# A change to a kernel

A Trainium2 kernel in raw Bass. Each change is traced through the code before it is run; then its result is given, and at the end why.

## The inputs

From the reference program:

~~~python
D_MODEL = 1024
BATCH = 1
SEQ = 256
DEPTH = 2
GRID_W = 64
CTX_LEN = 256
HEAD_DIM = 64
ATTN_SCALE = HEAD_DIM ** -0.5
BLOCK = 128
N_MIX_HEADS = D_MODEL // HEAD_DIM
A_HEADS = N_MIX_HEADS // 2
A_KV_HEADS = A_HEADS // 4
A_WINDOW = 128
B_HEADS = N_MIX_HEADS - A_HEADS
NA_KH_MAX = 8
NA_KW = 16
NA_QCOLS = 16
NA_KCOLS = 32
C_HEADS = D_MODEL // (2 * HEAD_DIM)
C_VDIM = 2 * HEAD_DIM
ROPE_THETA = 10000.0
ROPE_AXIS_DIM = HEAD_DIM // 2
FF_DIM = 256 * math.ceil(8 * D_MODEL / (3 * 256))
N_EXPERTS = 8
TOP_K = 2
EXPERT_FF = 7 * D_MODEL // 2
LN_EPS = 1e-5
N_EVEN = (DEPTH + 1) // 2
N_ODD = DEPTH // 2
DN_ALPHA = (2 * DEPTH) ** 0.25
DN_BETA = (8 * DEPTH) ** -0.25
MASK_VALUE = -1e30
A_Q = A_HEADS * HEAD_DIM
A_KV = A_KV_HEADS * HEAD_DIM
B_W = B_HEADS * HEAD_DIM
AB_SPLITS = [A_Q, A_Q + A_KV, A_Q + 2 * A_KV, A_Q + 2 * A_KV + B_W, A_Q + 2 * A_KV + 2 * B_W]
AB_IN = A_Q + 2 * A_KV + 3 * B_W
AB_OUT = A_Q + B_W
C_QK = C_HEADS * 2 * HEAD_DIM
~~~

The reference program's inputs, by name, type and shape:

~~~text
x: float32 [1, 256, 1024]
c: float32 [1, 1024]
ctx: float32 [1, 256, 1024]
c_ctx: float32 [1024]
w_mod: float32 [2, 1024, 6144]
b_mod: float32 [2, 6144]
ln_g: float32 [2, 2, 1024]
ln_b: float32 [2, 2, 1024]
w_in_ab: float32 [1, 1024, 2304]
w_out_ab: float32 [1, 1024, 1024]
sink_a: float32 [1, 8]
rpb_b: float32 [1, 8, 15, 31]
w_in_c: float32 [1, 1024, 3072]
w_out_c: float32 [1, 1024, 1024]
lam_c: float32 [1, 4, 64]
subln_c: float32 [1, 128]
w_ffn_up: float32 [1, 1024, 5632]
w_ffn_down: float32 [1, 2816, 1024]
w_router: float32 [1, 1024, 8]
w_exp_up: float32 [1, 8, 1024, 7168]
w_exp_down: float32 [1, 8, 3584, 1024]
~~~

## The kernel

This version passes the check below. Parts that the changes do not touch are left out, as marked.

~~~python
import math
from contextlib import ExitStack
import numpy as np
import concourse.bass as bass
from concourse import mybir
F32 = mybir.dt.float32
F32R = mybir.dt.float32r
U32 = mybir.dt.uint32
I32 = mybir.dt.int32
ALU = mybir.AluOpType
ACT = mybir.ActivationFunctionType
AX = mybir.AxisListType
P = 128
D = 1024
KT = D // P
SEQ = 256
CTX = 256
BLK = 4
TOK = BLK * P
DEPTH = 2
HD = 64
GRID_W = 64
# ... lines 23 to 27 left out
KH_MAX = 8
NKW = 16
# ... lines 30 to 35 stand in the diff
EPS = 1e-5
ALPHA = (2 * DEPTH) ** 0.25
SCALE = HD ** -0.5
MASK = -1e30 / SCALE
LAM_INIT = 0.8 - 0.6 * math.exp(-0.3)
# ... lines 41 to 47 stand in the diff
DR = 2 * ROWS - 1
DC = 2 * NKW - 1
ZL = 2 * GRID_W - 1
C_ID, C_ROT, C_MA, C_MB, C_COS, C_SIN, C_IOTA, C_ADD = 0, 128, 256, 768, 832, 1088, 1344, 1352
C_ALL = 1354
# ... lines 53 to 56 left out
NC = NE * PARTS
# ... lines 58 to 77 left out
    col = (np.arange(P) % GRID_W)[:, None]
# ... lines 79 to 82 left out
    half = HD // 2
# ... lines 84 to 115 left out
def trunk(nc, x, ctx_in, vecs, consts, item_consts, w_mod, ln_g, ln_b, w_in_ab, w_out_ab, sink_a, rpb, w_in_c,
          w_out_c, lam_c, subln, w_up, w_down, w_router, w_eup, w_edown, out):
    ctx = ExitStack()
    with ctx:
        base = 16512
        def sb(name, shape, dt, off):
            return nc.alloc_sbuf_tensor_at(name, shape, dt, offset=base + off)
        def sem(name):
            return ctx.enter_context(nc.semaphore(name))
        K = 1024
        X = sb("X", [P, BLK, D], F32, 0)
        HH = sb("HH", [P, KT, TOK], F32R, 16 * K)
        HL = sb("HL", [P, KT, TOK], F32R, 32 * K)
        ROWS_AT = sb("ROWS_AT", [P, KT, TOK], F32, 32 * K)
        RAW = sb("RAW", [P, RING, CW], F32, 48 * K)
        WH = sb("WH", [P, 2, CW], F32R, 80 * K)
        WL = sb("WL", [P, 2, CW], F32R, 96 * K)
        CN = sb("CN", [P, C_ALL], F32, 112 * K)
# ... lines 134 to 140 stand in the diff
        LAMP = sb("LAMP", [P, 4 * HD], F32, o); o += 1024
        SUBC = sb("SUBC", [P, 1], F32, o); o += 32
        SM = sb("SM", [P, 384], F32, o); o += 1536
        IDX = sb("IDX", [P, 8], U32, o); o += 32
        R0 = 125 * K
        assert o <= R0, o
        F = sb("F", [P, KT, TOK], F32, R0)
# ... lines 148 to 153 left out
        S = sb("S", [P, 2, 4, 512], F32, R0 + 58 * K)
        PT = sb("PT", [P, 2, 512], F32, R0 + 74 * K)
        PT0 = sb("PT0", [P, 4, 512], F32, R0 + 74 * K)
# ... lines 157 to 166 stand in the diff
        TMP = sb("TMP", [P, 512], F32, R0 + 80 * K)
        WR = sb("WR", [P, KT, NE], F32, R0 + 81 * K + 1024)
# ... lines 169 to 191 left out
        GATE3 = sb("GATE3", [P, D], F32, 16 * K)
        TMP3 = sb("TMP3", [P, 512], F32, 20 * K)
# ... lines 194 to 212 left out
        ACC = [sb(f"ACC{i}", [P, 512], F32, at) for i, at in enumerate((108 * K, 110 * K, R0 + 82624, o))]
# ... lines 214 to 216 left out
        SU = lambda g: SM[:, 32 + (g % 2) * 4:36 + (g % 2) * 4]
# ... lines 218 to 224 left out
        ST6 = SM[:, 96:144].rearrange("p (b s) -> p b s", b=4)
        MV = SM[:, 144:152].rearrange("p (b s) -> p b s", b=4)
        SV = SM[:, 152:156]
        SQ = SM[:, 156:160]
        RS = SM[:, 160:164]
        NMR = SM[:, 164:168]
# ... lines 231 to 242 left out
        PS = ctx.enter_context(nc.psum_tensor("PS", [P, 8, 512], F32))
        fbias = nc.dram_tensor("bias_rows", [B_HEADS * DR, GRID_W, ZL], F32, kind="Internal").ap()
        ident = CN[:, C_ID:C_ID + P]
        def mod_row(n):
            return ROWS_AT[:, n % 2 * 4:n % 2 * 4 + 4, TOK - P:TOK]
        chunks = []
# ... lines 249 to 253 left out
        for n0 in (0, 256, 512, 768, 1024, 1280, 1536):
# ... lines 255 to 257 left out
        C_OUT0 = len(chunks)
        for nh in range(2):
            for kh in range(2):
                move_chunk(w_out_ab[0], nh * 512, kh)
        C_UP = len(chunks)
        for st in range(FT // 2):
# ... lines 264 to 271 stand in the diff
            stat_chunk(wc, i * 256)
        for nh in range(2):
# ... lines 274 to 276 left out
        for nh in range(2):
            for kh in range(2):
                move_chunk(w_out_c[0], nh * 512, kh)
        C_MOE = len(chunks)
        loads = []
# ... lines 282 to 288 stand in the diff
        assert m_next == DEPTH * N_MOD
        pos = {("mod", m): m for m in range(2 * MOD_PRE)}
        pos.update({key: 2 * MOD_PRE + i for i, key in enumerate(loads)})
        def raw(kind, c):
            return RAW[:, pos[kind, c] % RING, :]
# ... lines 294 to 301 stand in the diff
        s_wr = sem("router_weights_landed")
# ... lines 303 to 305 left out
        s_modused = sem("mod_chunk_used")
# ... lines 307 to 312 stand in the diff
        s_modrow = sem("mod_row_copied")
        s_modcol = sem("mod_columns_in_psum")
        s_modc = sem("mod_columns_ready")
# ... lines 316 to 320 left out
        s_hps = sem("h_transposed")
        s_hf = sem("h_modulated")
        s_hr = sem("h_split")
# ... lines 324 to 326 left out
        s_rope = sem("rope_done")
# ... lines 328 to 346 left out
        s_gate = sem("gate_rows_ready")
        s_lnr = sem("norm_rows_landed")
        s_lnr3 = sem("last_norm_rows_landed")
        s_yps = sem("sublayer_out_in_psum")
        s_yread = sem("sublayer_out_read")
        s_var = sem("variance_ready")
        s_std = sem("deviation_ready")
        s_rs = sem("norm_scale_ready")
        s_xh = sem("normalised_block")
        s_ln = sem("norm_block_done")
        s_up = sem("up_in_psum")
        s_silg = sem("ffn_silu_done")
        s_mul = sem("ffn_product_done")
        s_gh = sem("ffn_hi_ready")
        s_gl = sem("ffn_lo_ready")
        s_dn = sem("ffn_down_chunk_done")
# ... lines 363 to 405 left out
        s_lame = sem("lambda_exp_done")
# ... lines 407 to 413 stand in the diff
        def n_keys(l, b):
            return CTX if l == 0 and b < 2 else TOK
# ... lines 416 to 419 left out
        def turn1_bank(q, half):
            return ((0, 1), (6, 7))[q][half]
        def osb1(q):
# ... lines 423 to 433 stand in the diff
            if g < 2:
# ... lines 435 to 477 left out
        used = []
        t, kh_n, y_n = 0, 0, 0
        for l in range(2):
# ... lines 481 to 484 left out
            for nh in range(2):
                kh_n += 1
                y_n += len(ln_blocks(2 * l))
# ... lines 488 to 494 stand in the diff
            slot = q % MRING
# ... lines 496 to 508 left out
        def count_load(eng):
            eng.wait_ge(s_tab, 1)
# ... lines 511 to 517 stand in the diff
                sp.dma_start(raw("mod", m), w_mod[l, nb, kh]).then_inc(landed("mod", m)[0], 16)
            for c in range(2 * MOD_PRE):
                if c >= RING:
                    sp.wait_ge(s_modused, c - RING + 1)
                load_mod(c)
            order_of = {v: k for k, v in pos.items()}
            for what, c in loads:
                before, cb = order_of[pos[what, c] - RING]
                sp.wait_ge(s_lo if before == "weight" else s_modused, cb + 1)
# ... lines 527 to 552 left out
        def _(gp):
# ... lines 554 to 579 left out
            for p in range(3):
# ... lines 581 to 584 left out
                gp.dma_start(LNR[:, 0, :], ln_g[p // 2, p % 2].partition_broadcast(P)).then_inc(s_lnr, 16)
                gp.dma_start(LNR[:, 1, :], ln_b[p // 2, p % 2].partition_broadcast(P)).then_inc(s_lnr, 16)
# ... lines 587 to 590 left out
        def _(pe):
            mm = nc.tensor.matmul
            def mm3(ps, ah, al, bh, bl, start, stop):
# ... lines 594 to 601 stand in the diff
                    at = (n % NB_MOD * 4 + j) * 2
                    last = mm(PS[:, bank, at:at + 2], mod_row(n)[:, j, :], CN[:, C_ADD:C_ADD + 2],
                              start=True, stop=True)
                return last
            def mod_half(n, kh, bank):
                pe.wait_ge(*landed("mod", 2 * n + kh))
                w = kview("m", raw("mod", 2 * n + kh))
                for k in range(4):
                    last = mm(PS[k * LANE:(k + 1) * LANE, bank, :], ST[:, kh * 4 + k, :], w[:, k, :],
                              start=(kh == 0), stop=(kh == 1))
                last.then_inc(s_modused, 1)
            def mod_rows(n0, n1, bank):
                for n in range(n0, n1):
                    if n - n0 >= 2:
                        pe.wait_ge(s_modrow, n - 1)
                    for kh in range(2):
                        mod_half(n, kh, n % 2)
# ... lines 619 to 628 stand in the diff
            def h_phase(h):
                bs = ln_blocks(h) if h == 3 else (0, 1, 2, 3)
                if h == 0:
                    pe.wait_ge(s_x, 64)
                    pe.wait_ge(s_modc, 1)
                else:
# ... lines 635 to 655 stand in the diff
                return c % 2
            def rope(l, i, tiles):
                for n, tt, j in rope_tiles(l, i):
                    pe.wait_ge(s_qdr, tiles)
                    if n >= 2:
                        pe.wait_ge(s_rope, n - 1)
                    mm(PS[:, 6 + n % 2, 0:SEQ], CN[:, C_ROT:C_ROT + P], tt[:, j, CTX:TOK],
                       start=True, stop=True).then_inc(s_rps, 1)
            def project(l):
# ... lines 665 to 672 left out
                def standing(w, cols, toks):
# ... lines 674 to 680 stand in the diff
                    return fill
                def plain(n0):
# ... lines 683 to 834 left out
                turn_block(1)
# ... lines 836 to 847 stand in the diff
                            tk = slice(b * P, (b + 1) * P)
# ... lines 849 to 852 left out
                            if kh == 1:
                                last.then_inc(s_yps, 1)
                        if kh == 0:
# ... lines 856 to 895 stand in the diff
                pe.wait_ge(s_wr, 16)
                pe.wait_ge(s_cm, 16)
                for i in range(2):
                    for k in range(KT):
                        last = mm(PS[:, i, 0:NE], F[:, k, (2 + i) * P:(3 + i) * P], WR[:, k, :],
# ... lines 901 to 932 left out
            def experts():
# ... lines 934 to 1095 left out
                pe.wait_ge(s_gev, n_it * KT + KT)
                pe.wait_ge(s_y, n_it * 10 + 10)
                gates(3)
                pe.wait_ge(s_gate, 12)
                scatter(0, 6)
                scatter(1, 7)
            h_phase(0)
# ... lines 1103 to 1113 stand in the diff
            h_phase(3)
# ... lines 1115 to 1117 left out
        def _(act):
            fn = nc.scalar.activation
            done = [0]
            def split(upto):
                for c in range(done[0], min(upto, C_MOE)):
# ... lines 1123 to 1129 stand in the diff
                fn(ST[:, :, s], VT[:, 96 + 8 * s:104 + 8 * s], ACT.Silu).then_inc(s_silu, 1)
            def mod_row_out(n, bank):
                act.wait_ge(s_modused, 2 * n + 2)
                fn(mod_row(n), PS[:, bank, :].rearrange("p (j q) -> p j q", j=4), ACT.Copy)\
                    .then_inc(s_modrow, 1)
            for n in range(MOD_PRE):
                mod_row_out(n, n % 2)
            act.wait_ge(s_lam, 1)
# ... lines 1138 to 1146 stand in the diff
                        last = fn(F[:, dt, lo:lo + 256], PS[:, dt % 4, lo:lo + 256], ACT.Identity,
                                  bias=MODC[:, l, seg * 8 + dt, s:s + 1],
                                  scale=MODC[:, l, (seg + 1) * 8 + dt, s:s + 1])
                    last.then_inc(s_hf, 1)
# ... lines 1151 to 1245 left out
            def gates(p):
                n = (0, 4, 8, 10)[p]
                for s in ((0, 1) if p < 2 else (1,)):
# ... lines 1249 to 1274 stand in the diff
                else:
# ... lines 1276 to 1287 stand in the diff
                for j in range(2):
                    act.wait_ge(s_up, 4 * st + j + 1)
                    if st >= 1:
                        act.wait_ge(s_mul, 2 * st - 1 + j)
# ... lines 1292 to 1312 stand in the diff
                act.wait_ge(s_gx, i + 1)
                fn(EV[:, 1:2], EV[:, 0:1], ACT.Exp).then_inc(s_ge, 1)
            act.wait_ge(*used[C_MOE - 1])
            def gathered(i, dt):
                act.wait_ge(s_gat, i * KT + (dt + 1))
                ps = PS[:, 7 if dt % 2 == 0 else 1, 0:SLOTS]
                shift, scale = MODC[:, 1, 24 + dt, 0:1], MODC[:, 1, 32 + dt, 0:1]
# ... lines 1320 to 1429 left out
        def _(dve):
# ... lines 1431 to 1435 left out
            def link(ins):
                ins.then_inc(chain_sem[0], 1)
                chain[0] += 1
                dve.wait_ge(chain_sem[0], term[0] + chain[0])
# ... lines 1440 to 1450 stand in the diff
            prod = SM[:, 240:368].rearrange("p (a c) -> p a c", a=2)
            link(v.tensor_tensor(prod, lp[:, :, 0, :], lp[:, :, 1, :], ALU.mult))
            v.reduce_sum(LT[:, 0:2], prod, AX.X).then_inc(s_lam, 1)
            link(v.tensor_scalar(SUBC[:, :], SUBC[:, :], 1.0 - LAM_INIT, None, ALU.mult))
            for l in range(DEPTH):
                for seg in (1, 4):
                    at = VT[:, l * 48 + seg * 8:l * 48 + seg * 8 + 8]
                    link(v.tensor_scalar(at, at, 1.0, None, ALU.add))
            mod_batches = [0]
            def mod_columns(n0, n1, bank):
                mod_batches[0] += 1
                dve.wait_ge(s_modcol, mod_batches[0])
                l, nb = divmod(n0, NB_MOD)
                nb, ne = nb * 4, (nb + n1 - n0) * 4
                ps = PS[:, bank, nb * 2:ne * 2].rearrange("p (n s) -> p n s", s=2)
                v.tensor_tensor(MODC[:, l, nb:ne, :], ps, VT[:, l * 48 + nb:l * 48 + ne].unsqueeze(2)
                                .to_broadcast([P, ne - nb, 2]), ALU.add).then_inc(s_modc, 1)
# ... lines 1468 to 1471 left out
            def mask_biases():
                dve.wait_ge(s_bl, 16 * ROWS * ROWS)
                for b in range(2):
# ... lines 1475 to 1497 stand in the diff
                dve.wait_ge(s_zero, 1)
                def front(gi, b, g):
                    nk = n_keys(0, b)
# ... lines 1501 to 1555 left out
                for i, (b, g) in enumerate(gs):
# ... lines 1557 to 1560 left out
                    if 1 <= i <= MOD_ATT:
                        n = MOD_PRE + i - 1
                        mod_columns(n, n + 1, 6)
# ... lines 1564 to 1569 stand in the diff
                    for j in range(4):
# ... lines 1571 to 1627 left out
                mean_squares(1)
# ... lines 1629 to 1657 stand in the diff
                dve.wait_ge(*((s_lnr3, 32) if p == 3 else (s_lnr, 32 * (p + 1))))
                for i, b in enumerate(bs):
                    xb = X[:, b, :]
                    dve.wait_ge(s_xh, ln_before[p] + i + 1)
# ... lines 1662 to 1676 stand in the diff
                if l == 0:
# ... lines 1678 to 1680 left out
                c0 = C_OUT0 if l == 0 else C_OUT1
# ... lines 1682 to 1716 stand in the diff
                link(v.tensor_copy(LG, PS[:, i, 0:NE]))
# ... lines 1718 to 1720 left out
                v.tensor_tensor(EV[:, 0:1], M8[:, 1:2], M8[:, 0:1], ALU.subtract).then_inc(s_gx, 1)
# ... lines 1722 to 1893 left out
def kernel(**inputs):
    import concourse.bacc as bacc
# ... lines 1896 to 1902 stand in the diff
    given["consts"] = shape_constants()
# ... lines 1904 to 1906 left out
    for name in INPUTS:
        a = given[name]
        arrays["in_" + name] = a
        args.append(nc.dram_tensor("in_" + name, a.shape, mybir.dt.from_np(a.dtype), kind="ExternalInput").ap())
    args.append(nc.dram_tensor("out_0", (1, SEQ, D), F32, kind="ExternalOutput").ap())
    trunk(nc, *args)
    return run_bass_kernel_spmd(nc, [arrays], core_ids=[0]).results[0]["out_0"]
~~~

## The check

Each version is built for the chip and then run in the instruction-level simulator with its race detector on. The run must end, and the outputs must be finite and agree with the reference within bounds. A version can fail by a data race, a semaphore race, a deadlock, NaN or inf, wrong values, a read of memory that it has not written, or a refusal by the build. The simulator fills memory that was never written with NaN and refuses most reads of bytes that still belong to an earlier tile.

## Change 1, to the kernel above

~~~diff
--- before.py
+++ after.py
@@ -30,6 +30,7 @@
 WINDOW = 128
 FF = 2816
 FT = FF // P
+DU = 1 + (FT - 2) // 4
 NE = 8
 EFF = 3584
 EFT = EFF // P
@@ -41,7 +42,7 @@
 CW = 2048
 NB_MOD = 6 * D // 512
 N_MOD = NB_MOD * 2
-MOD_PRE, MOD_ATT, MOD_GAP = 4, 13, (4, 3)
+MOD_PRE, MOD_ATT, MOD_DOWN = 4, 13, 6
 LANE = 32
 RING = 4
 MRING = 7
@@ -134,7 +135,7 @@
         o = 112 * K + 5440
         assert 4 * C_ALL <= 5440
         ZERO = sb("ZERO", [P, 512], F32, o); o += 2048
-        VT = sb("VT", [P, 112], F32, o); o += 448
+        VT = sb("VT", [P, 160], F32, o); o += 640
         ST = sb("ST", [P, KT, LANE], F32, o); o += 1024
         MODC = sb("MODC", [P, DEPTH, 48, 2], F32, o); o += 768
         SINK = sb("SINK", [P, A_HEADS], F32, o); o += 32
@@ -157,10 +158,11 @@
         OSB = sb("OSB", [P, D], F32, R0 + 78 * K)
         OSBX = sb("OSBX", [P, D], F32, R0 + 52 * K)
         VR = sb("VR", [112, P], F32, R0 + 62 * K)
+        VRN = sb("VRN", [48, P], F32, R0 + 62 * K + 512)
         ZP = sb("ZP", [B_HEADS * DR, ZL + 1], F32, R0 + 64 * K)
         GT = sb("GT", [P, FT, TOK], F32, R0)
-        GH = sb("GH", [P, 2, 2, TOK], F32R, R0 + 44 * K)
-        GL = sb("GL", [P, 2, 2, TOK], F32R, R0 + 52 * K)
+        GH = sb("GH", [P, 2, 4, TOK], F32R, R0 + 44 * K)
+        GL = sb("GL", [P, 2, 4, TOK], F32R, 16 * K)
         T = sb("T", [P, 2, 512], F32, R0 + 60 * K)
         GATE = sb("GATE", [P, 2, D], F32, R0 + 64 * K)
         LNR = sb("LNR", [P, 2, D], F32, R0 + 72 * K)
@@ -264,8 +266,10 @@
             stat_chunk(w_up[0], st * 256)
             stat_chunk(w_up[0], FF + st * 256)
         C_DN = len(chunks)
-        for j in range(FT // 2):
-            chunks.append(("d", w_down[0][j * 256:(j + 1) * 256, :].rearrange("(k p) n -> p k n", p=P)))
+        units = [(nh, u, 2 if u == 0 else 4, 0 if u == 0 else 4 * u - 2) for nh in range(2) for u in range(DU)]
+        for nh, u, nk, k0 in units:
+            rows = w_down[0][k0 * P:(k0 + nk) * P, nh * 512:(nh + 1) * 512]
+            chunks.append(("h" if u == 0 else "m", rows.rearrange("(k p) n -> p k n", p=P)))
         C_IN1 = len(chunks)
         wc = w_in_c[0]
         for i in range(8):
@@ -282,7 +286,7 @@
         m_next = 2 * MOD_PRE
         for c in range(C_MOE):
             loads.append(("weight", c))
-            rows_here = {C_OUT0: MOD_ATT, C_UP: MOD_GAP[0], C_IN1: MOD_GAP[1]}.get(c, 0)
+            rows_here = {C_OUT0: MOD_ATT, C_DN + DU + 2: 1}.get(c, int(C_DN <= c < C_DN + MOD_DOWN))
             for _ in range(2 * rows_here):
                 loads.append(("mod", m_next))
                 m_next += 1
@@ -294,8 +298,10 @@
         def landed(kind, c):
             return s_landed[pos[kind, c] % RING], 16 * (pos[kind, c] // RING + 1)
         def kview(kind, t):
-            k = {"s": 8, "m": 4, "d": 2}[kind]
-            return t.rearrange("p (k n) -> p k n", k=k)
+            k = {"s": 8, "m": 4, "h": 2}[kind]
+            return t[:, 0:CW // 2 if kind == "h" else CW].rearrange("p (k n) -> p k n", k=k)
+        def width(c):
+            return CW // 2 if chunks[c][0] == "h" else CW
         s_const = sem("constants_landed")
         s_x = sem("x_landed")
         s_small = sem("small_inputs_landed")
@@ -307,6 +313,7 @@
         s_hi = sem("weights_hi_ready")
         s_lo = sem("weights_lo_ready")
         s_khalf = sem("first_contraction_half_used")
+        s_fold = sem("norm_rows_folded")
         s_vt = sem("vectors_transposed")
         s_vtc = sem("vectors_copied")
         s_silu = sem("silu_c_ready")
@@ -407,7 +414,7 @@
         s_dve = sem("vector_chain")
         groups = [[(b, g) for b in range(4) for g in range(4)], [(b, g) for b in (2, 3) for g in range(4)]]
         NG0 = len(groups[0])
-        assert MOD_ATT <= NG0 - 3 and MOD_PRE + MOD_ATT + sum(MOD_GAP) == DEPTH * NB_MOD
+        assert MOD_ATT <= NG0 - 3 and MOD_PRE + MOD_ATT + MOD_DOWN + 1 == DEPTH * NB_MOD
         g_base = [0, NG0]
         pt_base = [0, 4 * NG0]
         NPT = 4 * NG0 + 2 * len(groups[1])
@@ -423,11 +430,22 @@
             return OSB if q == 0 else OSBX
         def ln_blocks(p):
             return (0, 1, 2, 3) if p < 2 else (2, 3)
+        h_before = [0, KT, 3 * KT, 5 * KT, 6 * KT]
         ln_before = [0, 4, 8, 10, 12]
         y_read = [0, 8, 16, 20]
         y_before = [0, 8, 8, 12]
         NT0 = 4 + 1 + 4 + 4 + 4 + 4
         NT1 = 8 + 8 + 8
+        def half_place(half, dt):
+            return (0, 4, 1, 5)[dt // 2] + 2 * half, dt % 2 * 2 * P
+        def gate_bank(p, s, half):
+            return (0 if p == 1 else 4) + s * 2 + half
+        def down_hi(i):
+            return GH[:, i % 2, :, :]
+        def down_lo(i):
+            return GH[:, 0, 2:4, :] if i == 0 else GL[:, i % 2, :, :]
+        def y_bank(p, nh, b):
+            return ((1 - nh) if p == 1 else nh) * 4 + b
         def head_of(l, g, j):
             if l == 1:
                 return 2 * g + j // 2, j % 2, 2 * g + j // 2
@@ -488,7 +506,7 @@
                 used += [(s_khalf, kh_n), (s_yps, y_n)]
             if l == 0:
                 used += [(s_up, 2 * i + 2) for i in range(FT)]
-                used += [(s_dn, j + 1 + (j == FT // 2 - 1)) for j in range(FT // 2)]
+                used += [(s_dn, nh * (DU + 3) + u + 1 + 3 * (u == DU - 1)) for nh, u, _, _ in units]
         assert len(used) == C_MOE and t == NT0 + NT1
         block = ctx.enter_context(nc.Block())
         def expert_raw(q):
@@ -511,7 +529,8 @@
             return eng.value_load(TAB[0:1, 0:1], min_val=2, max_val=NE)
         @block.sync
         def _(sp):
-            sp.dma_start(VR[:, :], vecs).then_inc(s_const, 16)
+            sp.dma_start(VR[:, :], vecs[0:112, :]).then_inc(s_const, 16)
+            sp.dma_start(VRN[:, :], vecs[112:160, :]).then_inc(s_const, 16)
             sp.dma_start(CN[:, :], consts).then_inc(s_const, 16)
             def load_mod(m):
                 l, nb, kh = m // N_MOD, m // 2 % NB_MOD, m % 2
@@ -594,8 +613,9 @@
                 mm(ps, ah, bh, start=start, stop=False)
                 mm(ps, ah, bl, start=False, stop=False)
                 return mm(ps, al, bh, start=False, stop=stop)
-            pe.wait_ge(s_const, 32)
-            nc.tensor.transpose(PS[:, 7, 0:112], VR[:, :], CN[0:112, C_ID:C_ID + 112]).then_inc(s_vt, 1)
+            pe.wait_ge(s_const, 48)
+            nc.tensor.transpose(PS[:, 7, 0:112], VR[:, :], CN[0:112, C_ID:C_ID + 112])
+            nc.tensor.transpose(PS[:, 7, 112:160], VRN[:, :], CN[0:48, C_ID:C_ID + 48]).then_inc(s_vt, 1)
             def mod_columns(n, bank):
                 pe.wait_ge(s_modrow, n + 1)
                 for j in range(4):
@@ -619,10 +639,6 @@
                     if n > n0:
                         mod_columns(n - 1, bank)
                 mod_columns(n1 - 1, bank).then_inc(s_modcol, 1)
-            def mod_gap(p):
-                pe.wait_ge(s_yread, 8 * p + 4)
-                n0 = MOD_PRE + MOD_ATT + sum(MOD_GAP[:p])
-                mod_rows(n0, n0 + MOD_GAP[p], 3)
             pe.wait_ge(s_silu, 2)
             pe.wait_ge(s_stz, 1)
             mod_rows(0, MOD_PRE, 2)
@@ -635,21 +651,31 @@
                     pe.wait_ge(s_ln, ln_before[h])
                 for dt in range(KT):
                     if dt >= 4:
-                        pe.wait_ge(s_hf, 8 * h + dt - 3)
-                    if dt == 3 and h in (1, 2):
-                        pe.wait_ge(s_modc, 1 + MOD_ATT + h)
+                        pe.wait_ge(s_hf, h_before[h] + dt - 3)
                     for b in bs:
                         last = nc.tensor.transpose(PS[:, dt % 4, b * P:(b + 1) * P],
                                                    X[:, b, dt * P:(dt + 1) * P], ident)
                     last.then_inc(s_hps, 1)
+            def h_halves(h):
+                for half in range(2):
+                    for j in range(2):
+                        b = 2 * half + j
+                        pe.wait_ge(s_xh, ln_before[h - 1] + b + 1)
+                        if j == 0:
+                            pe.wait_ge(s_yread, y_read[h - 1] + 4 + 2 * half + 2)
+                        for dt in range(KT):
+                            bank, at = half_place(half, dt)
+                            last = nc.tensor.transpose(PS[:, bank, at + j * P:at + (j + 1) * P],
+                                                       X[:, b, dt * P:(dt + 1) * P], ident)
+                            if j == 1:
+                                last.then_inc(s_hps, 1)
             def gates(p):
                 l, seg = p // 2, 2 if p % 2 == 0 else 5
                 for s, st in ((0, 1), (1, 0)) if l == 0 else ((1, 0),):
                     for half in range(2):
                         for j in range(4):
                             col = MODC[:, l, seg * 8 + half * 4 + j, st:st + 1].to_broadcast([P, P])
-                            last = mm(PS[:, 4 + s * 2 + half, j * P:(j + 1) * P], col, ident,
-                                      start=True, stop=True)
+                            last = nc.tensor.transpose(PS[:, gate_bank(p, s, half), j * P:(j + 1) * P], col, ident)
                         last.then_inc(s_gps, 1)
             def split_ready(c):
                 pe.wait_ge(s_lo, c + 1)
@@ -674,7 +700,10 @@
                     def fill(ps):
                         for k in range(KT):
                             if t[0] == t0:
-                                pe.wait_ge(s_hr, 16 * l + k + 1)
+                                if l == 0:
+                                    pe.wait_ge(s_hr, k + 1)
+                                elif k % 2 == 0:
+                                    pe.wait_ge(s_hr, 2 * KT + KT // 2 + k // 2 + 1)
                             last = mm3(ps, cols(WH, w, k), cols(WL, w, k), HH[:, k, toks], HL[:, k, toks],
                                        k == 0, k == KT - 1)
                         return last
@@ -836,12 +865,11 @@
             def project_out(l):
                 c = C_OUT0 if l == 0 else C_OUT1
                 pe.wait_ge(s_otr, 16 if l == 0 else 20)
+                pe.wait_ge(s_modc, 1 + MOD_ATT + 2 * l)
                 gates(2 * l)
                 for nh in range(2):
                     if nh == 1:
                         pe.wait_ge(s_gate, 4 if l == 0 else 10)
-                        if l == 0:
-                            pe.wait_ge(s_modc, 1 + MOD_ATT)
                     for kh in range(2):
                         w = split_ready(c)
                         for b in ln_blocks(2 * l):
@@ -856,40 +884,65 @@
                             last.then_inc(s_khalf, 1)
                         c += 1
             def ffn():
-                pe.wait_ge(s_hf, 16)
-                gates(1)
                 c = C_UP
                 for st in range(FT // 2):
                     if st == 1:
-                        pe.wait_ge(s_gate, 8)
+                        pe.wait_ge(s_hf, h_before[2])
                     if st >= 2:
                         pe.wait_ge(s_mul, 2 * (st - 1))
                     for gu in range(2):
                         w = split_ready(c)
                         for j in range(2):
                             for k in range(KT):
-                                if (st, gu, j) == (0, 0, 0):
-                                    pe.wait_ge(s_hr, 8 + k + 1)
+                                if (st, gu, j) == (0, 0, 0) and k % 2 == 0:
+                                    pe.wait_ge(s_hr, KT + KT // 2 + k // 2 + 1)
+                                    if k == 0:
+                                        pe.wait_ge(s_hf, h_before[1] + KT)
                                 last = mm3(PS[:, st % 2 * 4 + gu * 2 + j, :],
                                            kview("s", WH[:, w, :])[:, k, j * P:(j + 1) * P],
                                            kview("s", WL[:, w, :])[:, k, j * P:(j + 1) * P],
                                            HH[:, k, :], HL[:, k, :], k == 0, k == KT - 1)
                             last.then_inc(s_up, 1)
                         c += 1
-                pe.wait_ge(s_mul, FT)
-                for j in range(FT // 2):
+                pe.wait_ge(s_mul, FT - 2)
+                for i, (nh, u, nk, k0) in enumerate(units):
                     w = split_ready(c)
-                    pe.wait_ge(s_gl, j + 1)
-                    for nh in range(2):
-                        for b in range(BLK):
-                            tk = slice(b * P, (b + 1) * P)
-                            for k in range(2):
-                                last = mm3(PS[:, nh * 4 + b, :], GH[:, j % 2, k, tk], GL[:, j % 2, k, tk],
-                                           kview("d", WH[:, w, :])[:, k, nh * 512:(nh + 1) * 512],
-                                           kview("d", WL[:, w, :])[:, k, nh * 512:(nh + 1) * 512],
-                                           j == 0 and k == 0, j == FT // 2 - 1 and k == 1)
-                        if nh == 1 or j == FT // 2 - 1:
+                    pe.wait_ge(s_gl, i + 1)
+                    if i == DU:
+                        pe.wait_ge(s_gate, 8)
+                        pe.wait_ge(s_modc, 2 + MOD_ATT)
+                    kind = chunks[c][0]
+                    for b in range(BLK):
+                        tk = slice(b * P, (b + 1) * P)
+                        for k in range(nk):
+                            last = mm3(PS[:, y_bank(1, nh, b), :], down_hi(i)[:, k, tk], down_lo(i)[:, k, tk],
+                                       kview(kind, WH[:, w, :])[:, k, :], kview(kind, WL[:, w, :])[:, k, :],
+                                       u == 0 and k == 0, u == DU - 1 and k == nk - 1)
+                        if u == DU - 1:
                             last.then_inc(s_dn, 1)
+                    if u < DU - 1:
+                        last.then_inc(s_dn, 1)
+                    if i == 0:
+                        pe.wait_ge(s_mul, FT)
+                        gates(1)
+                        pe.wait_ge(s_gate, 8)
+                    if i < MOD_DOWN:
+                        n = MOD_PRE + MOD_ATT + i
+                        if i >= 2:
+                            pe.wait_ge(s_modrow, n - 1)
+                        for kh in range(2):
+                            mod_half(n, kh, n % 2)
+                        if i >= 1:
+                            mod_columns(n - 1, 2)
+                        if i == MOD_DOWN - 1:
+                            mod_columns(n, 2).then_inc(s_modcol, 1)
+                    if i == DU + 2:
+                        n = DEPTH * NB_MOD - 1
+                        pe.wait_ge(s_yread, y_read[1] + 2)
+                        for kh in range(2):
+                            mod_half(n, kh, 4)
+                    if i == DU + 3:
+                        mod_columns(n, 5).then_inc(s_modcol, 1)
                     c += 1
             def router():
                 pe.wait_ge(s_hf, 32)
@@ -1103,11 +1156,9 @@
             project(0)
             attention0()
             project_out(0)
-            mod_gap(0)
-            h_phase(1)
+            h_halves(1)
             ffn()
-            mod_gap(1)
-            h_phase(2)
+            h_halves(2)
             project(1)
             attention1()
             project_out(1)
@@ -1123,7 +1174,7 @@
                     act.wait_ge(*landed("weight", c))
                     if c >= 2:
                         act.wait_ge(*used[c - 2])
-                    fn(WH[:, c % 2, :], raw("weight", c), ACT.Copy).then_inc(s_hi, 1)
+                    fn(WH[:, c % 2, 0:width(c)], raw("weight", c)[:, 0:width(c)], ACT.Copy).then_inc(s_hi, 1)
                     done[0] = c + 1
             act.wait_ge(s_vtc, 1)
             for s in range(2):
@@ -1138,9 +1189,9 @@
             fn(LT[:, 2:4], LT[:, 0:2], ACT.Exp).then_inc(s_lame, 1)
             def h_phase(h):
                 l, seg = h // 2, 3 * (h % 2)
-                act.wait_ge(s_modc, {0: 1, 1: 1 + MOD_ATT, 2: 1 + MOD_ATT, 3: 3 + MOD_ATT}[h])
+                act.wait_ge(s_modc, 1 if h == 0 else 3 + MOD_ATT)
                 for dt in range(KT):
-                    act.wait_ge(s_hps, 8 * h + dt + 1)
+                    act.wait_ge(s_hps, h_before[h] + dt + 1)
                     for s, lo in ((1, 0), (0, CTX)):
                         if h == 3 and s == 1:
                             continue
@@ -1249,26 +1300,46 @@
                     for half in range(2):
                         act.wait_ge(s_gps, n + 1)
                         dst = GATE3 if p == 3 else GATE[:, s, :]
-                        fn(dst[:, half * 512:(half + 1) * 512], PS[:, 4 + s * 2 + half, :], ACT.Copy)\
+                        fn(dst[:, half * 512:(half + 1) * 512], PS[:, gate_bank(p, s, half), :], ACT.Copy)\
                             .then_inc(s_gate, 1)
                         n += 1
+            def root_table():
+                fn(SM[:, 247:248], CN[:, C_IOTA:C_IOTA + 1], ACT.Sqrt)
+            def norm_halves(p):
+                h = p + 1
+                l, seg = h // 2, 3 * (h % 2)
+                act.wait_ge(s_fold, 1)
+                def block(b):
+                    act.wait_ge(s_var, 4 * p + b + 1)
+                    fn(SQ[:, b:b + 1], SV[:, b:b + 1], ACT.Sqrt).then_inc(s_std, 1)
+                    act.wait_ge(s_rs, 4 * p + b + 1)
+                    fn(X[:, b, :], X[:, b, :], ACT.Identity, bias=NMR[:, b:b + 1], scale=RS[:, b:b + 1])\
+                        .then_inc(s_xh, 1)
+                def modulate(half, dts):
+                    for dt in dts:
+                        act.wait_ge(s_hps, h_before[h] + half * KT + dt + 1)
+                        bank, at = half_place(half, dt)
+                        fn(F[:, dt, half * CTX:(half + 1) * CTX], PS[:, bank, at:at + CTX], ACT.Identity,
+                           bias=MODC[:, l, seg * 8 + dt, 1 - half:2 - half],
+                           scale=MODC[:, l, (seg + 1) * 8 + dt, 1 - half:2 - half]).then_inc(s_hf, 1)
+                block(0)
+                block(1)
+                block(2)
+                modulate(0, range(0, 4))
+                block(3)
+                modulate(0, range(4, KT))
+                modulate(1, range(KT))
             def norm(p):
-                if p < 2:
-                    n0 = MOD_PRE + MOD_ATT + sum(MOD_GAP[:p])
-                    for n in range(n0, n0 + MOD_GAP[p] - 1):
-                        mod_row_out(n, n % 2)
-                act.wait_ge(s_var, p + 1)
+                act.wait_ge(s_var, 6 + p + 1)
                 n = len(ln_blocks(p))
                 fn(SQ[:, 0:n], SV[:, 0:n], ACT.Sqrt).then_inc(s_std, 1)
-                act.wait_ge(s_rs, p + 1)
+                act.wait_ge(s_rs, 6 + p + 1)
                 for i, b in enumerate(ln_blocks(p)):
                     fn(X[:, b, :], X[:, b, :], ACT.Identity, bias=NMR[:, i:i + 1], scale=RS[:, i:i + 1])\
                         .then_inc(s_xh, 1)
-                if p < 2:
-                    n0 += MOD_GAP[p] - 1
-                    mod_row_out(n0, n0 % 2)
             def mixer(l):
-                h_phase(2 * l)
+                if l == 0:
+                    h_phase(0)
                 project(l)
                 if l == 0:
                     attention0()
@@ -1276,12 +1347,20 @@
                     attention1()
                 gates(2 * l)
                 c0 = C_OUT0 if l == 0 else C_OUT1
+                if l == 0:
+                    root_table()
                 split(c0 + 5)
-                norm(2 * l)
+                if l == 1:
+                    norm(2)
             split(2)
             mixer(0)
-            h_phase(1)
-            gates(1)
+            norm_halves(0)
+            def product_hi(i):
+                nh, u, nk, k0 = units[i]
+                if i >= 2:
+                    act.wait_ge(*used[C_DN + i - 2])
+                act.wait_ge(s_mul, min(k0 + nk, FT))
+                fn(down_hi(i)[:, 0:nk, :], GT[:, k0:k0 + nk, :], ACT.Copy).then_inc(s_gh, 1)
             for st in range(FT // 2):
                 cg = C_UP + 2 * st
                 split(cg + 2)
@@ -1292,21 +1371,23 @@
                     fn(T[:, j, :], PS[:, st % 2 * 4 + j, :], ACT.Silu).then_inc(s_silg, 1)
                     if j == 0:
                         split(cg + 3)
-                if st < FT // 2 - 1:
-                    split(cg + 4)
-            split(C_DN + 2)
-            def product_hi(j):
-                if j >= 2:
-                    act.wait_ge(s_dn, j - 1)
-                act.wait_ge(s_mul, 2 * j + 2)
-                fn(GH[:, j % 2, :, :], GT[:, 2 * j:2 * j + 2, :], ACT.Copy).then_inc(s_gh, 1)
-            product_hi(0)
-            product_hi(1)
-            for j in range(FT // 2):
-                split(min(C_DN + j + 3, C_IN1 + 1))
-                if j + 2 < FT // 2:
-                    product_hi(j + 2)
-            norm(1)
+                split(cg + 4)
+                if st == 3:
+                    for i in range(2):
+                        product_hi(i)
+            for i in range(len(units)):
+                split(min(C_DN + i + 3, C_IN1 + 1))
+                if i == 0:
+                    gates(1)
+                if i < MOD_DOWN:
+                    n = MOD_PRE + MOD_ATT + i
+                    mod_row_out(n, n % 2)
+                if i == DU + 2:
+                    mod_row_out(DEPTH * NB_MOD - 1, 4)
+                if i + 2 < len(units):
+                    product_hi(i + 2)
+            root_table()
+            norm_halves(1)
             mixer(1)
             h_phase(3)
             for i in range(2):
@@ -1440,11 +1521,12 @@
             def split(upto):
                 for c in range(done[0], min(upto, C_MOE)):
                     dve.wait_ge(s_hi, c + 1)
-                    v.tensor_tensor(WL[:, c % 2, :], raw("weight", c), WH[:, c % 2, :].bitcast(F32),
+                    n = width(c)
+                    v.tensor_tensor(WL[:, c % 2, 0:n], raw("weight", c)[:, 0:n], WH[:, c % 2, 0:n].bitcast(F32),
                                     ALU.subtract).then_inc(s_lo, 1)
                     done[0] = c + 1
             dve.wait_ge(s_vt, 1)
-            v.tensor_copy(VT[:, :], PS[:, 7, 0:112]).then_inc(s_vtc, 1)
+            v.tensor_copy(VT[:, :], PS[:, 7, 0:160]).then_inc(s_vtc, 1)
             dve.wait_ge(s_vtc, 1)
             dve.wait_ge(s_small, 48)
             lp = LAMP[:, :].rearrange("p (a b c) -> p a b c", a=2, b=2)
@@ -1475,23 +1557,46 @@
                     rows = BIAS[:, b, :, :].rearrange("p h (r c) -> p (h r) c", r=ROWS)
                     mask = CN[:, C_MB:C_MB + GRID_W].unsqueeze(1).to_broadcast([P, B_HEADS * ROWS, GRID_W])
                     link(v.scalar_tensor_tensor(rows, rows, 1.0 / SCALE, mask, ALU.mult, ALU.add))
+            def fold(l, seg, j):
+                g, b = (VT[:, 112 + 8 * (2 * j + r):120 + 8 * (2 * j + r)].unsqueeze(2).to_broadcast([P, KT, 2])
+                        for r in range(2))
+                shift, scale = (MODC[:, l, 8 * (seg + r):8 * (seg + r + 1), :] for r in range(2))
+                tmp = SM[:, 368:384].rearrange("p (k s) -> p k s", s=2)
+                link(v.tensor_tensor(tmp, scale, b, ALU.mult))
+                link(v.tensor_tensor(shift, shift, tmp, ALU.add))
+                return v.tensor_tensor(scale, scale, g, ALU.mult)
+            def h_halves(h):
+                for half in range(2):
+                    toks = slice(half * CTX, (half + 1) * CTX)
+                    for k in range(0, KT, 2):
+                        dve.wait_ge(s_hf, h_before[h] + half * KT + k + 2)
+                        link(v.tensor_copy(HH[:, k:k + 2, toks], F[:, k:k + 2, toks]))
+                        v.tensor_tensor(HL[:, k:k + 2, toks], F[:, k:k + 2, toks],
+                                        HH[:, k:k + 2, toks].bitcast(F32), ALU.subtract).then_inc(s_hr, 1)
+            def spread(p, b):
+                xb = X[:, b, :]
+                dve.wait_ge(s_lnr, 32 * (p + 1))
+                dve.wait_ge(s_hps, h_before[p + 2])
+                link(v.tensor_tensor(xb, xb, LNR[:, 0, :], ALU.mult))
+                v.tensor_tensor(xb, xb, LNR[:, 1, :], ALU.add).then_inc(s_ln, 1)
             def h_phase(h):
                 toks = slice(0, TOK)
                 for dt in range(KT):
-                    dve.wait_ge(s_hf, 8 * h + dt + 1)
+                    dve.wait_ge(s_hf, h_before[h] + dt + 1)
                     link(v.tensor_copy(HH[:, dt, toks], F[:, dt, toks]))
                     v.tensor_tensor(HL[:, dt, toks], F[:, dt, toks], HH[:, dt, toks].bitcast(F32),
                                     ALU.subtract).then_inc(s_hr, 1)
             def rope(l, i):
                 cos, sin = CN[:, C_COS:C_COS + SEQ], CN[:, C_SIN:C_SIN + SEQ]
+                turned = OSB if l == 0 else OSBX
                 for n, tt, j in rope_tiles(l, i):
                     t = tt[:, j, CTX:TOK]
                     dve.wait_ge(s_rps, n + 1)
                     if n >= 1:
                         dve.wait_ge(s_rope, n)
-                    link(v.tensor_tensor(OSB[:, 0:SEQ], PS[:, 6 + n % 2, 0:SEQ], sin, ALU.mult))
+                    link(v.tensor_tensor(turned[:, 0:SEQ], PS[:, 6 + n % 2, 0:SEQ], sin, ALU.mult))
                     link(v.tensor_tensor(t, t, cos, ALU.mult))
-                    v.tensor_tensor(t, t, OSB[:, 0:SEQ], ALU.add).then_inc(s_rope, 1)
+                    v.tensor_tensor(t, t, turned[:, 0:SEQ], ALU.add).then_inc(s_rope, 1)
             def attention0():
                 gs = groups[0]
                 n_sink = [0]
@@ -1564,6 +1669,9 @@
                     if i + 1 < len(gs):
                         normalise(i + 1)
                 block_lo(NG0 - 1)
+                dve.wait_ge(s_modc, 1 + MOD_ATT)
+                fold(0, 3, 0)
+                fold(1, 0, 1).then_inc(s_fold, 1)
             def attention1():
                 def front(i):
                     gi = NG0 + i
@@ -1629,29 +1737,48 @@
                 block_scale(1)
                 block_lo(1)
             def residual(p, nh):
+                dve.wait_ge(s_gate, (4, 8, 10, 12)[p])
+                for b in ln_blocks(p):
+                    residual_block(p, nh, b)
+            def residual_block(p, nh, b):
                 bs = ln_blocks(p)
-                dve.wait_ge(s_gate, (4, 8, 10, 12)[p])
-                for i, b in enumerate(bs):
-                    half = slice(nh * 512, (nh + 1) * 512)
-                    if p == 1:
-                        dve.wait_ge(s_dn, FT // 2 + nh)
-                    elif p < 3:
-                        dve.wait_ge(s_yps, y_before[p] + nh * len(bs) + i + 1)
-                    y = ACC[i * 2 + nh][:, :] if p == 3 else PS[:, nh * 4 + b, :]
-                    gate = GATE3[:, half] if p == 3 else GATE[:, b // 2, half]
-                    tmp = TMP3 if p == 3 else TMP
-                    link(v.tensor_tensor(tmp[:, :], y, gate, ALU.mult))
-                    v.scalar_tensor_tensor(X[:, b, half], X[:, b, half], ALPHA, tmp[:, :],
-                                           ALU.mult, ALU.add).then_inc(s_yread, 1)
-                    dve.wait_ge(s_yread, y_read[p] + nh * len(bs) + i + 1)
-                    link(v.bn_stats(ST6[:, i, nh * 6:nh * 6 + 6], X[:, b, half]))
+                i = bs.index(b)
+                half = slice(nh * 512, (nh + 1) * 512)
+                if p == 1:
+                    dve.wait_ge(s_dn, nh * (DU + 3) + DU + b)
+                elif p < 3:
+                    dve.wait_ge(s_yps, y_before[p] + nh * len(bs) + i + 1)
+                y = ACC[i * 2 + nh][:, :] if p == 3 else PS[:, y_bank(p, nh, b), :]
+                gate = GATE3[:, half] if p == 3 else GATE[:, b // 2, half]
+                tmp = TMP3 if p == 3 else TMP
+                link(v.tensor_tensor(tmp[:, :], y, gate, ALU.mult))
+                v.scalar_tensor_tensor(X[:, b, half], X[:, b, half], ALPHA, tmp[:, :],
+                                       ALU.mult, ALU.add).then_inc(s_yread, 1)
+                dve.wait_ge(s_yread, y_read[p] + nh * len(bs) + i + 1)
+                link(v.bn_stats(ST6[:, i, nh * 6:nh * 6 + 6], X[:, b, half]))
+            def norm_halves(p):
+                def variance(b):
+                    link(v.bn_aggr(MV[:, b, :], ST6[:, b, :]))
+                    v.tensor_scalar(SV[:, b:b + 1], MV[:, b, 1:2], EPS, None, ALU.add).then_inc(s_var, 1)
+                def scale(b):
+                    dve.wait_ge(s_std, 4 * p + b + 1)
+                    link(v.reciprocal(RS[:, b:b + 1], SQ[:, b:b + 1]))
+                    v.scalar_tensor_tensor(NMR[:, b:b + 1], MV[:, b, 0:1], -1.0, RS[:, b:b + 1], ALU.mult, ALU.mult)\
+                        .then_inc(s_rs, 1)
+                for b in range(BLK):
+                    residual_block(p, 1, b)
+                    if b >= 1:
+                        scale(b - 1)
+                    variance(b)
+                scale(BLK - 1)
+                h_halves(p + 1)
             def norm(p):
                 bs = ln_blocks(p)
                 for i, b in enumerate(bs):
                     link(v.bn_aggr(MV[:, i, :], ST6[:, i, :]))
                 n = len(bs)
                 v.tensor_scalar(SV[:, 0:n], MV[:, 0:n, 1], EPS, None, ALU.add).then_inc(s_var, 1)
-                dve.wait_ge(s_std, p + 1)
+                dve.wait_ge(s_std, 6 + p + 1)
                 link(v.reciprocal(RS[:, 0:n], SQ[:, 0:n]))
                 v.scalar_tensor_tensor(NMR[:, 0:n], MV[:, 0:n, 0], -1.0, RS[:, 0:n], ALU.mult, ALU.mult)\
                     .then_inc(s_rs, 1)
@@ -1662,15 +1789,15 @@
                     rows = LNR3 if p == 3 else LNR
                     link(v.tensor_tensor(xb, xb, rows[:, 0, :], ALU.mult))
                     v.tensor_tensor(xb, xb, rows[:, 1, :], ALU.add).then_inc(s_ln, 1)
-                if p < 2:
-                    n0 = MOD_PRE + MOD_ATT + sum(MOD_GAP[:p])
-                    mod_columns(n0, n0 + MOD_GAP[p], 3)
             def mixer(l):
-                h_phase(2 * l)
+                if l == 0:
+                    h_phase(0)
                 for i, (c, _) in enumerate(projection(l)):
                     split(c + 2)
                     if i >= 1:
                         rope(l, i - 1)
+                    if l == 1 and 2 <= i < 2 + BLK:
+                        spread(1, i - 2)
                     if l == 0 and i == 5:
                         mask_biases()
                 dve.wait_ge(s_rope, N_ROPE0 if l == 0 else N_ROPE)
@@ -1682,35 +1809,50 @@
                 split(c0 + 4)
                 residual(2 * l, 0)
                 split(c0 + 5)
-                residual(2 * l, 1)
-                norm(2 * l)
+                if l == 0:
+                    norm_halves(0)
+                else:
+                    residual(2, 1)
+                    norm(2)
+            def product_lo(i):
+                nh, u, nk, k0 = units[i]
+                dve.wait_ge(s_gh, i + 1)
+                if i == 1:
+                    dve.wait_ge(s_up, 2 * FT)
+                v.tensor_tensor(down_lo(i)[:, 0:nk, :], GT[:, k0:k0 + nk, :], down_hi(i)[:, 0:nk, :].bitcast(F32),
+                                ALU.subtract).then_inc(s_gl, 1)
             split(2)
             mixer(0)
-            h_phase(1)
             for st in range(FT // 2):
                 cg = C_UP + 2 * st
                 split(cg + 3)
                 for j in range(2):
-                    if j == 1 and st < FT // 2 - 1:
+                    if j == 1:
                         split(cg + 4)
                     dve.wait_ge(s_silg, 2 * st + j + 1)
                     dve.wait_ge(s_up, 4 * st + 3 + j)
                     v.tensor_tensor(GT[:, 2 * st + j, :], T[:, j, :], PS[:, st % 2 * 4 + 2 + j, :],
                                     ALU.mult).then_inc(s_mul, 1)
-            split(C_DN + 2)
-            def product_lo(j):
-                dve.wait_ge(s_gh, j + 1)
-                v.tensor_tensor(GL[:, j % 2, :, :], GT[:, 2 * j:2 * j + 2, :], GH[:, j % 2, :, :].bitcast(F32),
-                                ALU.subtract).then_inc(s_gl, 1)
-            product_lo(0)
+                if 1 <= st <= BLK:
+                    spread(0, st - 1)
+                if st == 5:
+                    dve.wait_ge(s_mul, 2 * st + 2)
+                    product_lo(0)
             product_lo(1)
-            for j in range(FT // 2):
-                split(min(C_DN + j + 3, C_IN1 + 1))
-                if j + 2 < FT // 2:
-                    product_lo(j + 2)
-            residual(1, 0)
-            residual(1, 1)
-            norm(1)
+            for i in range(len(units)):
+                split(min(C_DN + i + 3, C_IN1 + 1))
+                if i + 2 < len(units):
+                    product_lo(i + 2)
+                if i == MOD_DOWN - 2:
+                    n = MOD_PRE + MOD_ATT
+                    mod_columns(n, n + MOD_DOWN, 2)
+                if i == DU:
+                    dve.wait_ge(s_ln, 4)
+                    residual(1, 0)
+                if i == DU + 3:
+                    n = DEPTH * NB_MOD - 1
+                    mod_columns(n, n + 1, 5)
+            norm_halves(1)
             mixer(1)
             for i in range(2):
                 dve.wait_ge(s_lg, i + 1)
@@ -1896,7 +2038,9 @@
     from concourse.bass_utils import run_bass_kernel_spmd
     given = {k: np.ascontiguousarray(v) for k, v in inputs.items()}
     given["vecs"] = np.concatenate([given["b_mod"].reshape(-1, P), given["c"].reshape(-1, P),
-                                    given["c_ctx"].reshape(-1, P)], axis=0)
+                                    given["c_ctx"].reshape(-1, P)]
+                                   + [given[n][l, j].reshape(-1, P) for l, j in ((0, 0), (0, 1), (1, 0))
+                                      for n in ("ln_g", "ln_b")], axis=0)
     given["w_mod"] = in_chunks(given["w_mod"].reshape(DEPTH, 2, 4, P, NB_MOD, 512), (0, 4, 1, 3, 2, 5))
     given["w_exp_up"] = in_chunks(given["w_exp_up"].reshape(NE, 2, 4, P, 2, EFF // 512, 512), (0, 4, 5, 1, 3, 2, 6))
     given["w_exp_down"] = in_chunks(given["w_exp_down"].reshape(NE, EFF // 512, 4, P, 2, 512), (0, 4, 1, 3, 2, 5))
~~~

### Trace

1. Hunks in order.
- Constants: DU = 1 + (22-2)//4 = 6; MOD_GAP becomes MOD_DOWN = 6.
- Memory: VT grows to 160 columns; VRN is new; GH doubles to 16 KiB; GL moves to 16K, over HH.
- Chunks: 12 down units, kind "h" or "m". The mod loads are interleaved at C_DN..C_DN+5 and at C_DN+8.
- Helpers: `width`, s_fold, `h_before`, bank helpers, new `used` for s_dn.
- SP: loads VRN. PE: second vector transpose, `h_halves`, gates as transposes in banks from `gate_bank`, new `ffn` with mod halves between units.
- ACT: `norm_halves`, `root_table`, a new down loop with gates(1) inside.
- DVE: `fold`, `h_halves`, `spread`, `residual_block`, `norm_halves`, `product_lo`. Host: 48 more vector rows.

2. Space. From 112K the visible items are 5440+2048+640+1024+768+32+1024+32+1536+32 = 12576 bytes, and R0 is 13312 above 112K, so `assert o <= R0` holds on these lines. VRN covers R0+62K+512 to R0+63K, below ZP at 64K. GH ends at R0+60K, where T starts. All of these fit.

3. Vectors. Rows 112:160 hold g and b for (0,0), (0,1), (1,0). `fold(0,3,0)` takes 112 and 120; `fold(1,0,1)` takes 128 and 136. Layer-1 segments 0 and 1 come from n = 12..15, and `dve.wait_ge(s_modc, 1 + MOD_ATT)` covers n up to 16. The fold gives shift + scale*b and scale*g, which is right for a normalised X. `pe.wait_ge(s_const, 48)` matches three DMAs.

4. Does GL over HH get written while the up matmuls read HH? down_lo(0) lies in GH[:, 0, 2:4]. product_lo(1) runs after `dve.wait_ge(s_up, 2 * FT)`, all 44 up results. product_hi(2) rewrites GH[:, 0] only after used[C_DN], s_dn >= 1. Closed by those waits.

5. Banks. Unit 0 writes y banks 4..7 after s_mul >= 20, when st = 9 has been consumed. gates(1) use banks 0..3 after s_mul >= 22. The mod rows of units 0..5 use banks 0 and 1 and their columns use bank 2, after s_gate >= 8. In `h_halves(1)`, half 0 uses banks 0, 4, 1, 5 once s_yread reaches 6, and half 1 uses 2, 6, 3, 7 once it reaches 8. Both match what has been read out.

6. s_modc counts: 1, then 13 more give 14, then the batch of six at DVE i = 4 gives 15, then the last row gives 16. PE at i = DU waits for 15, and project_out(1) waits for 16. Consistent. s_dn: nh = 0 counts 1..5 for u = 0..4, then 9 after u = 5; `used` gives 9. Consistent.

7. Ring order in the down phase, RING = 4. C_DN = C_UP + 22. For c = C_DN one row is added, so two mod loads follow. Before it m_next = 8 + 26 = 34. The list from C_DN is: index 0 W(C_DN), 1 mod 34, 2 mod 35, 3 W(C_DN+1), 4 mod 36, 5 mod 37, 6 W(C_DN+2).
The SP takes `before, cb = order_of[pos[what, c] - RING]` and waits for it. For index 3 that is index -1, weight C_DN-1, on s_lo. For index 6 it is index 2, mod 35, so the SP waits for s_modused >= 36.

8. Who raises s_modused to 36? MOD_PRE and MOD_ATT rows 0..16 give 34 halves. Halves 35 and 36 are `mod_half(n, kh, n % 2)` with n = 17 in PE's unit i = 0. In PE order, before it, stand `gates(1)` and `pe.wait_ge(s_gate, 8)`. s_gate holds 4 after gates(0), so 8 needs all four copies of ACT's gates(1).

9. Can ACT reach gates(1)? The last st = 10 has cg = C_UP + 20, and `split(cg + 4)` ends at C_DN + 2, so chunks C_DN and C_DN+1 are done. product_hi(0) and (1) were issued at st = 3 (s_mul 2 and 6). The next loop begins at i = 0 with `split(min(C_DN + i + 3, C_IN1 + 1))`, which processes c = C_DN+2 and runs `act.wait_ge(*landed("weight", c))`. Only after it comes `if i == 0: gates(1)`.

10. Does something break this circle? Chunk C_DN+2 is index 6. Its DMA is behind the SP's wait for s_modused >= 36; that needs PE's mod_half(17, 1); that is behind s_gate >= 8; that needs ACT's gates(1), which is behind the landing of C_DN+2. ACT queue order is strict FIFO and the SP waits in its own stream. The other ACT wait, used[C_DN] = (s_dn, 1), is met by unit 0, and so does not matter. No other printed increment of s_modused or s_gate can stand in, and timing does not alter the counts. Every schedule stops here, with DVE stopped too at s_hi for C_DN+2.

11. As a check on the slot sum: could W(C_DN+2) share a slot with an already used chunk? pos is 2*MOD_PRE + list index, and the difference of 4 is exact, so the earlier holder is mod 35, whose data PE has not read. The wait is real.

12. Remaining places. s_hf now counts 8+16+16+8 = 48, yet `router` keeps `pe.wait_ge(s_hf, 32)`. h_phase(3) only brings PE to s_hf >= 44, so the router may read F[:, 4..7] and write banks 0 and 1 while ACT still works on dt 4..7. The s_wr and s_cm waits are on DMA-sized counts whose issuing lines are left out. This is a likely race, but it stands later than the stop in step 10.

13. s_hr: h1 gives 9..16 and PE waits for 13..16; h2 gives 17..24 and project(1) waits for 21..24. Both are right. `spread` waits for s_hps >= h_before[p + 2], so every transpose of X is finished before it is scaled.

14. Weighing: the three-party wait at the start of the down projection is certain on every schedule and is met before the router race. The forecast is a hang: ACT waits for a weight, SP for a used mod chunk, PE for gate rows, and ACT for its own earlier wait.

Verdict before the run: it deadlocks (chance of passing: 3 in 100).

### Result

The version failed with a data race.

~~~text
PsumBankConflict: PSUM bank conflict (core 0): Activation READ(PS) and the earlier PE WRITE(PS) both use PSUM bank 0, partitions 0-31, and nothing orders them: the earlier instruction is PE instruction #1414 and engine Activation is only synchronized with PE instructions through #1413.
Prior Instruction I-3610 :  PE Matmult out=[dt.float32@PS_set+384:[[4096, 128], [1, 128]]] in=[dt.float32@CN_56_set:[[1354, 128], [1, 128]], dt.float32@X_49_set+1152:[[4096, 128], [1, 128]]] start_tensor_calc=True stop_tensor_calc=True is_transpose=True tile_size=(128, 128) tile_position=(0, 0)  update:S[h_transposed]++1
Current Instruction I-9604 : ACT Activation wait:S[h_transposed]>=9 out=[dt.float32@F_66_set:[[4096, 128], [1, 256]]] in=[dt.float32@PS_set:[[4096, 128], [1, 256]], dt.float32@MODC_60_set+49:[[192, 128], [1, 1]], dt.float32@MODC_60_set+65:[[192, 128], [1, 1]], 0] func=ActivationFunctionType.Identity  update:S[h_modulated]++1
~~~

## Trying a fix

PE's transpose of block 1, dt 1 writes bank 0 from column 384. ACT's F activation, waiting for h_transposed >= 9, reads bank 0 columns 0 to 255. `half_place` gives dt 0 and 1 one bank, yet `modulate` waits only for `dt + 1`, that is 8 + 1, so PE may still write the bank. Every even dt has this fault. The wait must cover the pair: `dt // 2 * 2 + 2`. Delaying the reader leaves layout and increments alone. Behind it stand two more faults: the circle of step 10, cut by placing ACT's gates(1) before the split that needs C_DN + 2, and step 12's router, where s_hf totals 48 and `pe.wait_ge(s_hf, 32)` must become `h_before[4]`.

~~~diff
--- before.py
+++ after.py
@@ -946,5 +946,5 @@
                     c += 1
             def router():
-                pe.wait_ge(s_hf, 32)
+                pe.wait_ge(s_hf, h_before[4])
                 pe.wait_ge(s_wr, 16)
                 pe.wait_ge(s_cm, 16)
@@ -1318,5 +1318,5 @@
                 def modulate(half, dts):
                     for dt in dts:
-                        act.wait_ge(s_hps, h_before[h] + half * KT + dt + 1)
+                        act.wait_ge(s_hps, h_before[h] + half * KT + dt // 2 * 2 + 2)
                         bank, at = half_place(half, dt)
                         fn(F[:, dt, half * CTX:(half + 1) * CTX], PS[:, bank, at:at + CTX], ACT.Identity,
@@ -1377,7 +1377,7 @@
                         product_hi(i)
             for i in range(len(units)):
-                split(min(C_DN + i + 3, C_IN1 + 1))
                 if i == 0:
                     gates(1)
+                split(min(C_DN + i + 3, C_IN1 + 1))
                 if i < MOD_DOWN:
                     n = MOD_PRE + MOD_ATT + i
~~~

The last transpose into each bank now precedes ACT's first read of it, and the largest wait is still the half's own count of 8. With gates(1) first, PE reaches `mod_half` for row 17 before ACT needs C_DN + 2; later rows follow one unit apart without a circle. The router waits for all 48 modulations. The risk lies in left-out lines that may hold old counts, or in space shared with LNR or OSBX. A pass is more likely than not. Chance of passing: 72 in 100.

The patched version passed the check.

The run confirms that the three edits together satisfy the check; it tested none of them alone, and the patched version was not run on a chip. The threshold cures the reported fault. It gives up ACT's read of an even `dt` while PE transposes the next one. That the moved `gates(1)` and the router's count of 48 were needed rests on the printed counts. The moved `gates(1)` does not make PE reach `mod_half` for row 17 before ACT comes to its wait for C_DN + 2; it only lets PE reach it while ACT waits there.

## Why change 1 failed

The deciding rule is on the PSUM page of the Trainium skill: TensorE writing while ScalarE reads one bank and quadrant collides even at disjoint columns, raises an error and mostly gives the reader wrong data. A chip would be exposed to this whenever the two overlap. Before the change, `h_phase` gave each `dt` a bank of its own, `dt % 4`. It raised `s_hps` after the last block, and PE waited for `s_hf` before using that bank again.

The trace in hindsight. Step 5 stopped short. It says "Both match what has been read out", having compared PE's writes only with DVE's earlier reads (`s_yread` 6 and 8). No step put ACT's read wait in `modulate` beside `half_place`. Listing dt 0 and 1 gives bank 0 at columns 0 and 256, and a threshold of 9 against 10 shows the gap.

Step 7 picks a late stop. Index 5 (mod 37) already needs index 1 (mod 34), so SP waits for `s_modused` >= 35 before it reaches index 6.

The circle itself recounts as real: ACT's `split` of C_DN+2 stands before `gates(1)`, while PE's first mod half needs `s_gate` >= 8. No run showed it, since the race at `h_halves(1)` comes before `ffn`. The router suspicion of step 12 (32 against a total of 48) also recounts, and no run showed it either. The patched version changes both places, so its pass does not tell what either would have done alone. Step 14 rightly puts the hang before the router, but its forecast of a hang fails because the bank race comes earlier still.

To carry over. When several transposes are packed into one PSUM bank, check that every write into the bank and quadrant that another engine reads is ordered before or after that read, not only the writes to the columns it reads.
